# Attention phase: scratch placement of the cumulative forget gate inside the probabilities buffer, and the Vector engine's waits in the first score tiles

A Trainium2 kernel in raw Bass, reviewed for correctness before it was run.

## The reference

~~~python
import math
import jax, jax.numpy as jnp
from jax import lax
import numpy as np
D_MODEL = 1024
BATCH = 1
SEQ = 1024
DEPTH = 1
DEC_BATCH = 8
DEC_SEQ = 1
PAST_LEN = 1024
PAGE_SIZE = 128
DA_HEADS = 4
DA_QK_DIM = 64
DA_V_DIM = 2 * DA_QK_DIM
FX_HEADS = 8
FX_DIM = 64
DA_Q_COLS = DA_HEADS * 2 * DA_QK_DIM
DA_K_COLS = DA_HEADS * 2 * DA_QK_DIM
DA_V_COLS = DA_HEADS * DA_V_DIM
FX_COLS = FX_HEADS * FX_DIM
D_IN = DA_Q_COLS + DA_K_COLS + DA_V_COLS + 3 * FX_COLS + FX_HEADS
MIX_WIDTH = DA_HEADS * DA_V_DIM + FX_HEADS * FX_DIM
D_FF = 2816
CONV_W = 3
ROPE_THETA = 10000.0
Q_BLOCK = 128
NORM_EPS = 1e-6
kernel_name = "hymba_diff_fox_convffn_step"
def _rmsnorm(x, g):
    x32 = x.astype(jnp.float32)
    y = x32 * lax.rsqrt(jnp.mean(x32 * x32, axis=-1, keepdims=True) + NORM_EPS)
    return (y * g.astype(jnp.float32)).astype(x.dtype)
def _rope(x, pos):
    half = x.shape[-1] // 2
    inv = ROPE_THETA ** (-jnp.arange(half, dtype=jnp.float32) / half)
    ang = pos.astype(jnp.float32)[:, None] * inv[None, :]
    cos = jnp.cos(ang)[:, None, :]
    sin = jnp.sin(ang)[:, None, :]
    x32 = x.astype(jnp.float32)
    x1, x2 = x32[..., :half], x32[..., half:]
    return jnp.concatenate([x1 * cos - x2 * sin, x2 * cos + x1 * sin], axis=-1).astype(x.dtype)
def _project(h, w_in, b_f, pos):
    B, S, _ = h.shape
    z = h @ w_in
    o = 0
    qa = z[..., o:o + DA_Q_COLS].reshape(B, S, DA_HEADS, 2, DA_QK_DIM); o += DA_Q_COLS
    ka = z[..., o:o + DA_K_COLS].reshape(B, S, DA_HEADS, 2, DA_QK_DIM); o += DA_K_COLS
    va = z[..., o:o + DA_V_COLS].reshape(B, S, DA_HEADS, DA_V_DIM); o += DA_V_COLS
    qf = z[..., o:o + FX_COLS].reshape(B, S, FX_HEADS, FX_DIM); o += FX_COLS
    kf = z[..., o:o + FX_COLS].reshape(B, S, FX_HEADS, FX_DIM); o += FX_COLS
    vf = z[..., o:o + FX_COLS].reshape(B, S, FX_HEADS, FX_DIM); o += FX_COLS
    f_logit = z[..., o:o + FX_HEADS]
    q1 = _rope(qa[..., 0, :], pos)
    q2 = _rope(qa[..., 1, :], pos)
    ka_rot = jnp.concatenate([_rope(ka[..., 0, :], pos), _rope(ka[..., 1, :], pos)], axis=-1)
    logf = jax.nn.log_sigmoid(f_logit.astype(jnp.float32) + b_f.astype(jnp.float32))
    return q1, q2, ka_rot, va, qf, kf, vf, logf
def _causal_mask(qpos, kpos):
    return kpos[None, :] <= qpos[:, None]
def _diff_attend(q1, q2, k1, k2, v, qpos, kpos, lam):
    scale = DA_QK_DIM ** -0.5
    mask = _causal_mask(qpos, kpos)
    def probs(q, k):
        s = jnp.einsum('bqhd,bkhd->bhqk', q, k, preferred_element_type=jnp.float32) * scale
        s = jnp.where(mask, s, jnp.finfo(jnp.float32).min)
        return jax.nn.softmax(s, axis=-1)
    a = probs(q1, k1) - lam * probs(q2, k2)
    return jnp.einsum('bhqk,bkhe->bqhe', a.astype(v.dtype), v)
def _fox_attend(q, k, v, cq, ck, qpos, kpos):
    scale = FX_DIM ** -0.5
    mask = _causal_mask(qpos, kpos)
    s = jnp.einsum('bqhd,bkhd->bhqk', q, k, preferred_element_type=jnp.float32) * scale
    bias = jnp.transpose(cq, (0, 2, 1))[..., :, None] - jnp.transpose(ck, (0, 2, 1))[..., None, :]
    s = jnp.where(mask, s + bias, jnp.finfo(jnp.float32).min)
    p = jax.nn.softmax(s, axis=-1)
    return jnp.einsum('bhqk,bkhe->bqhe', p.astype(v.dtype), v)
def _prompt_attention(q1, q2, ka, va, qf, kf, vf, cf, lam):
    B, S = q1.shape[0], q1.shape[1]
    n_blocks = S // Q_BLOCK
    kpos = jnp.arange(S)
    k1, k2 = ka[..., :DA_QK_DIM], ka[..., DA_QK_DIM:]
    def block(i):
        s0 = i * Q_BLOCK
        sl = lambda a: lax.dynamic_slice_in_dim(a, s0, Q_BLOCK, axis=1)
        qpos = s0 + jnp.arange(Q_BLOCK)
        oa = _diff_attend(sl(q1), sl(q2), k1, k2, va, qpos, kpos, lam)
        of = _fox_attend(sl(qf), kf, vf, sl(cf), cf, qpos, kpos)
        return oa, of
    oa, of = lax.map(block, jnp.arange(n_blocks))
    unblock = lambda o: jnp.moveaxis(o, 0, 1).reshape(B, S, o.shape[3], o.shape[4])
    return unblock(oa), unblock(of)
def _merge(oa, of, subln_g, lam_init, w_o):
    B, S = oa.shape[0], oa.shape[1]
    oa = _rmsnorm(oa, subln_g) * (1.0 - lam_init)
    o = jnp.concatenate([oa.reshape(B, S, -1), of.reshape(B, S, -1)], axis=-1)
    return o @ w_o
def _conv_ffn(x, prev, pre_g, w_gate, w_up, conv_w, conv_b, w_down, post_g):
    h = _rmsnorm(x, pre_g)
    g = h @ w_gate
    u = h @ w_up
    S = g.shape[1]
    gp = jnp.concatenate([prev.astype(g.dtype), g], axis=1)
    c = conv_b
    for j in range(CONV_W):
        c = c + conv_w[j] * gp[:, j:j + S]
    a = jax.nn.gelu(c, approximate=True) * u
    out = a @ w_down
    return x + _rmsnorm(out, post_g), gp[:, -(CONV_W - 1):]
def setup_inputs(seed: int = 0) -> dict:
    key = jax.random.key(seed)
    ks = iter(jax.random.split(key, 40))
    f32 = jnp.float32
    nrm = lambda shape, s=1.0: jax.random.normal(next(ks), shape, f32) * s
    n_pages = PAST_LEN // PAGE_SIZE
    n_pool = (DEC_BATCH * n_pages * 5) // 4
    perm = jax.random.permutation(next(ks), n_pool)[:DEC_BATCH * n_pages]
    page_table = perm.reshape(DEC_BATCH, n_pages).astype(jnp.int32)
    return {
        "x_prompt": nrm((BATCH, SEQ, D_MODEL)),
        "x_sample": nrm((DEC_BATCH, DEC_SEQ, D_MODEL)),
        "cache_diff_k": nrm((DEPTH, n_pool, PAGE_SIZE, DA_HEADS, 2 * DA_QK_DIM)),
        "cache_diff_v": nrm((DEPTH, n_pool, PAGE_SIZE, DA_HEADS, DA_V_DIM)),
        "cache_fox_k": nrm((DEPTH, n_pool, PAGE_SIZE, FX_HEADS, FX_DIM)),
        "cache_fox_v": nrm((DEPTH, n_pool, PAGE_SIZE, FX_HEADS, FX_DIM)),
        "cache_fox_logf": jax.nn.log_sigmoid(3.0 + nrm((DEPTH, n_pool, PAGE_SIZE, FX_HEADS))),
        "state_ffn_conv": nrm((DEPTH, DEC_BATCH, CONV_W - 1, D_FF)),
        "page_table": page_table,
        "attn_pre_g": 1.0 + nrm((DEPTH, D_MODEL), 0.02),
        "w_in": nrm((DEPTH, D_MODEL, D_IN), D_MODEL ** -0.5),
        "b_f": 3.0 + nrm((DEPTH, FX_HEADS), 0.1),
        "lam_q1": nrm((DEPTH, DA_QK_DIM), 0.1),
        "lam_k1": nrm((DEPTH, DA_QK_DIM), 0.1),
        "lam_q2": nrm((DEPTH, DA_QK_DIM), 0.1),
        "lam_k2": nrm((DEPTH, DA_QK_DIM), 0.1),
        "subln_g": 1.0 + nrm((DEPTH, DA_V_DIM), 0.02),
        "w_o": nrm((DEPTH, MIX_WIDTH, D_MODEL), MIX_WIDTH ** -0.5),
        "attn_post_g": 1.0 + nrm((DEPTH, D_MODEL), 0.02),
        "ffn_pre_g": 1.0 + nrm((DEPTH, D_MODEL), 0.02),
        "w_gate": nrm((DEPTH, D_MODEL, D_FF), D_MODEL ** -0.5),
        "w_up": nrm((DEPTH, D_MODEL, D_FF), D_MODEL ** -0.5),
        "conv_w": nrm((DEPTH, CONV_W, D_FF), CONV_W ** -0.5),
        "conv_b": nrm((DEPTH, D_FF), 0.02),
        "w_down": nrm((DEPTH, D_FF, D_MODEL), D_FF ** -0.5),
        "ffn_post_g": 1.0 + nrm((DEPTH, D_MODEL), 0.02),
    }
def reference(x_prompt, x_sample, cache_diff_k, cache_diff_v, cache_fox_k, cache_fox_v,
              cache_fox_logf, state_ffn_conv, page_table, attn_pre_g, w_in, b_f,
              lam_q1, lam_k1, lam_q2, lam_k2, subln_g, w_o, attn_post_g, ffn_pre_g,
              w_gate, w_up, conv_w, conv_b, w_down, ffn_post_g):
    f32 = jnp.float32
    B, S = x_prompt.shape[0], x_prompt.shape[1]
    DB, DS = x_sample.shape[0], x_sample.shape[1]
    past_len = page_table.shape[1] * PAGE_SIZE
    pos_p = jnp.arange(S)
    pos_s = past_len + jnp.arange(DS)
    kpos_s = jnp.arange(past_len + DS)
    xp, xs = x_prompt, x_sample
    pk_a, pv_a, pk_f, pv_f, plf, pconv = [], [], [], [], [], []
    sk_a, sv_a, sk_f, sv_f, slf, sconv = [], [], [], [], [], []
    for l in range(DEPTH):
        lam_init = 0.8 - 0.6 * math.exp(-0.3 * l)
        lam = (jnp.exp(jnp.sum(lam_q1[l].astype(f32) * lam_k1[l].astype(f32)))
               - jnp.exp(jnp.sum(lam_q2[l].astype(f32) * lam_k2[l].astype(f32))) + lam_init)
        h = _rmsnorm(xp, attn_pre_g[l])
        q1, q2, ka, va, qf, kf, vf, logf = _project(h, w_in[l], b_f[l], pos_p)
        cf = jnp.cumsum(logf, axis=1)
        oa, of = _prompt_attention(q1, q2, ka, va, qf, kf, vf, cf, lam)
        xp = xp + _rmsnorm(_merge(oa, of, subln_g[l], lam_init, w_o[l]), attn_post_g[l])
        prev0 = jnp.zeros((B, CONV_W - 1, D_FF), xp.dtype)
        xp, conv_p = _conv_ffn(xp, prev0, ffn_pre_g[l], w_gate[l], w_up[l], conv_w[l],
                               conv_b[l], w_down[l], ffn_post_g[l])
        pk_a.append(ka); pv_a.append(va); pk_f.append(kf); pv_f.append(vf)
        plf.append(logf); pconv.append(conv_p)
        h = _rmsnorm(xs, attn_pre_g[l])
        q1s, q2s, kas, vas, qfs, kfs, vfs, logfs = _project(h, w_in[l], b_f[l], pos_s)
        gather = lambda c: c[l][page_table].reshape((DB, past_len) + c.shape[3:])
        ka_all = jnp.concatenate([gather(cache_diff_k).astype(kas.dtype), kas], axis=1)
        va_all = jnp.concatenate([gather(cache_diff_v).astype(vas.dtype), vas], axis=1)
        kf_all = jnp.concatenate([gather(cache_fox_k).astype(kfs.dtype), kfs], axis=1)
        vf_all = jnp.concatenate([gather(cache_fox_v).astype(vfs.dtype), vfs], axis=1)
        lf_all = jnp.concatenate([gather(cache_fox_logf).astype(f32), logfs], axis=1)
        cf_all = jnp.cumsum(lf_all, axis=1)
        oa_s = _diff_attend(q1s, q2s, ka_all[..., :DA_QK_DIM], ka_all[..., DA_QK_DIM:],
                            va_all, pos_s, kpos_s, lam)
        of_s = _fox_attend(qfs, kf_all, vf_all, cf_all[:, past_len:], cf_all, pos_s, kpos_s)
        xs = xs + _rmsnorm(_merge(oa_s, of_s, subln_g[l], lam_init, w_o[l]), attn_post_g[l])
        xs, conv_s = _conv_ffn(xs, state_ffn_conv[l], ffn_pre_g[l], w_gate[l], w_up[l],
                               conv_w[l], conv_b[l], w_down[l], ffn_post_g[l])
        sk_a.append(kas); sv_a.append(vas); sk_f.append(kfs); sv_f.append(vfs)
        slf.append(logfs); sconv.append(conv_s)
    return (xp, xs,
            jnp.stack(pk_a), jnp.stack(pv_a), jnp.stack(pk_f), jnp.stack(pv_f),
            jnp.stack(plf), jnp.stack(pconv),
            jnp.stack(sk_a), jnp.stack(sv_a), jnp.stack(sk_f), jnp.stack(sv_f),
            jnp.stack(slf), jnp.stack(sconv))
_drawn_inputs = setup_inputs
def setup_inputs(seed=0):
    import zlib
    import numpy as np
    out = dict(_drawn_inputs(seed))
    spreads = {}
    factors = {'lam_q2': 8.0,
     'subln_g': 3.59,
     'attn_post_g': 3.51,
     'ffn_pre_g': 2.781,
     'conv_b': 5.025,
     'ffn_post_g': 16.997,
     'cache_fox_logf': 2.99}
    for name, (base, spread) in spreads.items():
        noise = np.random.default_rng([zlib.crc32(name.encode()), seed]).standard_normal(out[name].shape)
        drawn = base * np.exp(spread * noise) if base else spread * noise
        out[name] = __import__('jax').numpy.asarray(drawn.astype(out[name].dtype))
    for name, factor in factors.items():
        out[name] = (out[name] * factor).astype(out[name].dtype)
    return out
~~~

## The kernel before

This version failed with a data race:

~~~text
RaceCondition: Single-core race (core 0)
WRITE(probs_55_5076) without proper synchronization with prior op READ(probs_55_5076) that updates b_gate_stored to 16, but this WRITE only waited on b_gate_stored >= 0. The prior op is SDMA packets on HWDGE queue of SP (qSPDynamicHW) engines 0,1,2,3,4,5,6,7 (#321 on engine 0).
Prior Instruction I-5446 :  SP DMACopy wait:S[b_cb_step]>=2 out=[dt.float32@gate_dram_set:[[1024, 8], [1, 1024]]] in=[dt.float32@probs_55_5076_set+1024:[[6144, 8], [1, 1024]]] queue=qSPDynamicHW mode=Copy oob_is_err=True cce_op=AluOpType.bypass single_packet=False ant_dge_precooked=True  update:S[b_gate_stored]+=16
Current Instruction I-6207 : DVE TENSOR_TENSOR_REDUCE_ADD_MIN wait:S[b_qk_done1]>=1 out=[dt.float32@probs_55_5076_set+1024:[[6144, 128], [1, 128]], dt.float32@stat_68_5440_set+1:[[64, 128], [1, 1]]] in=[dt.float32@PS_set+512:[[4096, 128], [1, 128]], dt.float32@zeros_mask_65_5437_set+896:[[1024, 128], [1, 128]], 100000000000000000000000000000000000000, -1] isa_opcode=174 verify=True op_name=TENSOR_TENSOR_REDUCE_ADD_MIN rd1_en=True subdim=0 shape=CustomDveShape.TTSS imm2=0.0 row=1 perf_max=0 stateful=False 
~~~

Parts that the change does not touch are left out, as marked.

~~~python
import math
from contextlib import ExitStack
import numpy as np
import concourse.bass as bass
from concourse import mybir
F32 = mybir.dt.float32
F32R = mybir.dt.float32r
BF16 = mybir.dt.bfloat16
I32 = mybir.dt.int32
ALU = mybir.AluOpType
ACT = mybir.ActivationFunctionType
AX = mybir.AxisListType.X
P = 128
D = 1024
KC = D // P
SEQ = 1024
NT = SEQ // P
DB = 8
TOK = SEQ + DB
THIRD = TOK // 3
PAGES = 8
PAST = PAGES * P
NPOOL = DB * PAGES * 5 // 4
MAPS = 8
HD = 64
GRP = MAPS * HD
FF = 2816
FC = FF // P
EPS = 1e-6
LAM_INIT = 0.8 - 0.6 * math.exp(0.0)
SCALE = HD ** -0.5
NEG = -1e37
THETA = 10000.0
LO_ROW = 32
QA, KA, QF, KF, VA, VF = range(6)
BLOCK_COL = {QA: 0, KA: 512, VA: 1024, QF: 1536, KF: 2048, VF: 2560}
ORDER = [QA, QF, KA, KF, VA, VF]
F_COL = 3072
C_ID, C_MASK, C_SUFFIX, C_ONES, C_HM, C_SELB, C_SIGN, C_ROPE, C_SELH = (
    0, 128, 256, 384, 512, 1024, 1032, 1040, 1040 + 9 * P)
C_END = C_SELH + MAPS * P
# ... lines 42 to 85 left out
HT_BYTES = 4 * KC * TOK
R_HI, R_LO = 0, HT_BYTES
R_ID = 2 * HT_BYTES + 512
R_SMALL = R_ID + 512
R_F = R_SMALL + 256
R_PT = R_F + 864
R_OS = R_SMALL + 1408
R_FREE = R_OS + 4 * D
R_LF = R_OS + 1024
R_WO = R_FREE + 4 * NT * D
R_ZS = R_FREE + 4 * (4 * KC * GRP + 6 * GRP + 6 * GRP + (NT + 1) * P + KC * P)
R_SCORES = R_ZS + 4 * (6 * GRP + 8 * GRP)
R_ROPE = R_ZS - 4 * (KC * P + (NT + 1) * P)
R_TMP = R_ROPE - 8 * GRP
def project(nc, io, place):
# ... lines 101 to 107 left out
    RAW = 3
# ... lines 109 to 116 left out
    KP = 4
    kpage = view(place.at(o, "k_page", KP * 2 * GRP), s=KP, n=2 * GRP)
    x_sb = [place.at(at, f"x{n}", D) for n, at in enumerate((o, o + 4 * D, R_TMP - 16 * GRP, R_TMP - 8 * GRP))]
    XS = len(x_sb)
# ... lines 121 to 132 left out
    sem = lambda n: io["ctx"].enter_context(nc.semaphore("a_" + n))
# ... lines 134 to 150 left out
    PS = io["PS"]
# ... lines 152 to 155 left out
    NS = NT + 1
# ... lines 157 to 169 left out
    with nc.Block() as block:
# ... lines 171 to 257 left out
        def _(act):
# ... lines 259 to 298 left out
            for j, (i, t) in enumerate(steps):
# ... lines 300 to 305 left out
                if t == NT:
                    act.activation(zraw[0:DB, j % 2, :], bank[LO_ROW:LO_ROW + DB, :], ACT.Copy).then_inc(evac, 1)
                elif is_rope(i, t):
                    act.activation(zraw[:, j % 2, :], bank, ACT.Copy).then_inc(evac, 1)
                else:
# ... lines 311 to 315 left out
                if t < NT:
                    def pending(i=i, t=t, j=j, slot=slot, blk=blk):
# ... lines 318 to 323 left out
                        act.dma_start(dst, zst[:, slot, :]).then_inc(stored[slot], 16)
                elif blk in outs_of:
                    def pending(i=i, blk=blk):
                        act.wait_ge(z_done, zr_count[(i + 1) * NS])
# ... lines 328 to 483 left out
VP_PLACES = ([R_FREE + 8 * GRP * s for s in range(4)]
             + [R_FREE + 4 * (4 * KC * GRP) + 8 * GRP * s for s in range(3)]
             + [8 * GRP * s for s in range(4)] + [R_WO + 4 * (4 + s) * D for s in range(4)])
VP, VP_EARLY = len(VP_PLACES), 7
def value_pages(io, place):
    slots = [place.at(at, f"v_page{s}", 2 * GRP) for s, at in enumerate(VP_PLACES)]
    if "vp_in" not in io:
        io["vp_in"] = [(io["ctx"].enter_context(io["nc"].semaphore(f"d_vp_in{s}")), 0) for s in range(VP - len(io["loads_through"]))] + io["loads_through"]
# ... lines 492 to 499 left out
def decode_constants(io, place):
    consts = place.at(R_ROPE, "consts", C_ROPE - C_SUFFIX)
    lamv = view(place.at(R_TMP, "lam_vectors", 6 * HD), v=6, n=HD)
    if "d_consts_in" not in io:
        io["d_consts_in"] = io["ctx"].enter_context(io["nc"].semaphore("d_consts_in"))
# ... lines 505 to 509 left out
def attention_inputs(io, place):
# ... lines 511 to 513 left out
    vr = view(place.at(o, "v_rows", 2 * NT * P), s=2, t=NT, n=P); o += 8 * NT * P
    probs = view(place.at(o, "probs", 6 * SEQ), s=6, n=SEQ); o += 24 * SEQ
    assert o <= R_ZS
    craw = probs[:, 2, 0:4 * P].rearrange("p (a h n) -> p a h n", a=2, h=2)
    if "b_load_in" not in io:
        io["b_load_in"] = [io["ctx"].enter_context(io["nc"].semaphore(f"b_{n}")) for n in ("load_in0", "load_in1", "consts_in")]
# ... lines 520 to 525 left out
    def load_unit(sp, u, parts=(0, 1, 2)):
# ... lines 527 to 529 left out
        for dst, src, at in [k_q_v[n] for n in parts]:
            sp.dma_start(dst, src[:, at:at + P].rearrange("(t p) c -> p t c", p=P)).then_inc(load_in[u % 2], 16)
    return qk, vr, probs, craw, load_in, consts_in, load_constants, load_unit
def decode(nc, io, place):
    ident = place.at(R_ID, "ident", P)
# ... lines 535 to 544 left out
    consts, lamv, consts_in, _ = decode_constants(io, place)
    suffix, ones = consts[:, 0:P], consts[:, P:2 * P]
    hm = consts[:, C_HM - C_SUFFIX:C_HM - C_SUFFIX + GRP]
    selb = consts[:, C_SELB - C_SUFFIX:C_SELB - C_SUFFIX + DB]
# ... lines 549 to 560 left out
    PS = io["PS"]
    DOUT, FB, MT, MC, NM, LC, OD, OF = (PS[:, n, :] for n in (0, 1, 2, 3, 4, 5, 6, 7))
    mx, mxc, l_r, coef, lam = (cols[:, n:n + 1] for n in range(5))
    lsum = cols[:, 6:8]
    sem = lambda n: io["ctx"].enter_context(nc.semaphore("d_" + n))
# ... lines 566 to 570 left out
    with nc.Block() as block:
# ... lines 572 to 593 left out
            act.wait_ge(v_step, io["D_PN"])
            act.activation(npad[0:DB, :], npad[0:DB, :], ACT.Exp).then_inc(e_done, 1)
            act.wait_ge(zeroed, 1)
            act.wait_ge(e_done, 2)
            for b in range(DB):
                act.activation(epad[:, 1, b * PAGES:(b + 1) * PAGES, b * MAPS:(b + 1) * MAPS], sc5[:, 1, b, :, :], ACT.Copy).then_inc(padded, 1)
        @block.vector
        def _(dve):
            count = [0]
            def step(ins):
                ins.then_inc(v_step, 1)
                count[0] += 1
                dve.wait_ge(v_step, count[0])
            dve.wait_ge(consts_in, 80)
            step(dve.tensor_tensor(lfpad[0:DB, :].rearrange("p (b m) -> p b m", b=DB),
                                   f_sb[0:DB, 64:72].rearrange("p (b m) -> p b m", b=1).to_broadcast([DB, DB, MAPS]),
                                   diag8[:, 0], ALU.mult))
            step(dve.tensor_tensor(prod[0:DB, 0:GRP], zs[0:DB, QA, :], zs[0:DB, KA, :], ALU.mult))
            step(dve.tensor_tensor(prod[0:DB, GRP:], zs[0:DB, QF, :], zs[0:DB, KF, :], ALU.mult))
            step(dve.tensor_reduce(snew[0:DB, :], prod[0:DB, :].rearrange("p (m c) -> p m c", c=HD), AX, ALU.add))
            step(dve.scalar_tensor_tensor(npad[0:DB, :].rearrange("p (k b m) -> p k b m", k=2, b=DB)[:, 0],
                                          snew[0:DB, 0:MAPS].rearrange("p (b m) -> p b m", b=1).to_broadcast([DB, DB, MAPS]), SCALE,
                                          diag8[:, 0], ALU.mult, ALU.mult))
            step(dve.scalar_tensor_tensor(npad[0:DB, :].rearrange("p (k b m) -> p k b m", k=2, b=DB)[:, 1],
                                          snew[0:DB, MAPS:].rearrange("p (b m) -> p b m", b=1).to_broadcast([DB, DB, MAPS]), SCALE,
                                          diag8[:, 1], ALU.mult, ALU.mult))
            assert count[0] == io["D_PADS"]
            for n in range(2):
                dve.tensor_tensor(lamv[:, 4 + n, :], lamv[:, 2 * n, :], lamv[:, 2 * n + 1, :], ALU.mult).then_inc(lam_step, 1)
            dve.wait_ge(lam_step, 2)
            dve.tensor_reduce(lsum, lamv[:, 4:6, :], AX, ALU.add).then_inc(lam_step, 1)
            dve.wait_ge(lam_step, 4)
            step(dve.tensor_scalar(lam, lsum[:, 0:1], lsum[:, 1:2], LAM_INIT, ALU.subtract, ALU.add))
            step(dve.tensor_scalar(small[:, 50:51], lam, -1.0, None, ALU.mult))
            step(dve.tensor_scalar(sck[:, 0, :], sck[:, 0, :], SCALE, None, ALU.mult))
            dve.wait_ge(fb_done, 1)
            step(dve.scalar_tensor_tensor(sck[:, 1, :], sck[:, 1, :], SCALE, FB, ALU.mult, ALU.add))
            step(dve.tensor_reduce(m1[:, :].rearrange("p (k b m) -> p k b m", k=2, b=DB)[:, 0], sc5[:, 0].rearrange("p b n m -> p b m n"), AX, ALU.max))
            step(dve.tensor_reduce(m1[:, :].rearrange("p (k b m) -> p k b m", k=2, b=DB)[:, 1], sc5[:, 1].rearrange("p b n m -> p b m n"), AX, ALU.max))
            assert count[0] == io["D_M1"]
            dve.wait_ge(mt_done, 2)
            step(dve.tensor_reduce(mx, MT[:, 0:P], AX, ALU.max))
            step(dve.tensor_tensor(mx, mx, MC[:, 0:1], ALU.max))
            step(dve.tensor_scalar(diag[:, :], ident[:, :], mx, -1.0, ALU.mult, ALU.mult))
            assert count[0] == io["D_DIAG"]
            dve.wait_ge(nm_done, 1)
            step(dve.tensor_copy(negm[:, :], NM[:, 0:P]))
            for k in range(2):
                nb = negm[:, :].rearrange("p (k b n m) -> p k b n m", k=2, b=DB, n=1)[:, k].to_broadcast([P, DB, PAGES, MAPS])
                step(dve.tensor_tensor(sc5[:, k], sc5[:, k], nb, ALU.add))
            assert count[0] == io["D_SUB"]
            step(dve.tensor_tensor(npad[0:DB, :], npad[0:DB, :], negm[0:DB, :], ALU.add))
            step(dve.tensor_scalar(npad[0:DB, :], npad[0:DB, :], 0.0, None, ALU.min))
            assert count[0] == io["D_PN"]
            dve.wait_ge(e_done, 2)
            step(dve.tensor_tensor(npad[0:DB, :].rearrange("p (k b m) -> p k b m", k=2, b=DB)[:, 0], npad[0:DB, :].rearrange("p (k b m) -> p k b m", k=2, b=DB)[:, 0], diag8[:, 0], ALU.mult))
            step(dve.tensor_tensor(npad[0:DB, :].rearrange("p (k b m) -> p k b m", k=2, b=DB)[:, 1], npad[0:DB, :].rearrange("p (k b m) -> p k b m", k=2, b=DB)[:, 1], diag8[:, 1], ALU.mult))
            for k in range(2):
                step(dve.tensor_reduce(m1[:, :].rearrange("p (k b m) -> p k b m", k=2, b=DB)[:, k], sc5[:, k].rearrange("p b n m -> p b m n"), AX, ALU.add))
            assert count[0] == io["D_L"]
            dve.wait_ge(zeroed, 1)
            for b in range(DB):
                dve.tensor_copy(epad[:, 0, b * PAGES:(b + 1) * PAGES, b * MAPS:(b + 1) * MAPS], sc5[:, 0, b, :, :]).then_inc(padded, 1)
            dve.wait_ge(lc_done, 1)
            step(dve.reciprocal(l_r, LC[:, 0:1]))
            step(dve.tensor_scalar(coef, sgn[:, 1:2], small[:, 50:51], sgn[:, 0:1], ALU.mult, ALU.add))
            step(dve.tensor_tensor(coef, coef, l_r, ALU.mult))
            dve.wait_ge(v_used, DB * PAGES)
            step(dve.scalar_tensor_tensor(gated[:, :], DOUT, coef, hm, ALU.mult, ALU.mult))
            assert count[0] == io["D_GATED"]
            dve.wait_ge(sel_done, 1)
            step(dve.tensor_copy(osamp[0:DB, 0:GRP], OD[0:DB, :]))
            step(dve.tensor_copy(osamp[0:DB, GRP:], OF[0:DB, :]))
        @block.tensor
        def _(pe):
            pe.wait_ge(consts_in, 80)
            pe.wait_ge(v_step, 1)
            fb3 = FB.rearrange("p (b n) -> p b n", b=DB)
            pe.matmul(fb3, suffix, lf[:, :, :], start=True, stop=False, skip_group_check=True)
            for d in range(1, PAGES):
                n = (PAGES - d) * MAPS
                pe.matmul(fb3[:, :, 0:n], ones, lf[:, :, d * MAPS:], start=False, stop=False, skip_group_check=True)
            pe.matmul(FB.rearrange("p (b n m) -> p b n m", b=DB, m=MAPS), ones[0:DB, :],
                      lfpad[0:DB, :].rearrange("p (b n m) -> p b n m", b=DB, n=1).to_broadcast([DB, DB, PAGES, MAPS]),
                      start=False, stop=True, skip_group_check=True).then_inc(fb_done, 1)
            pe.wait_ge(v_step, io["D_M1"])
            pe.transpose(MT[:, 0:P], m1[:, :], ident[:, :]).then_inc(mt_done, 1)
            pe.matmul(MC[:, 0:1], npad[0:DB, :], ones[0:DB, 0:1], start=True, stop=True).then_inc(mt_done, 1)
            pe.wait_ge(v_step, io["D_DIAG"])
            pe.matmul(NM[:, 0:P], ones, diag[:, :], start=True, stop=True).then_inc(nm_done, 1)
            pe.wait_ge(v_step, io["D_L"])
            pe.matmul(LC[:, 0:1], m1[:, :], ones[:, 0:1], start=True, stop=False)
            pe.matmul(LC[:, 0:1], npad[0:DB, :], ones[0:DB, 0:1], start=False, stop=True).then_inc(lc_done, 1)
            pe.wait_ge(padded, 2 * DB)
            for k, g in enumerate((VA, VF)):
                pe.matmul(DOUT[k * HD:(k + 1) * HD, :], npad[0:DB, k * HD:(k + 1) * HD], zs[0:DB, g, :], start=True, stop=False,
                          skip_group_check=True)
            for g in range(DB * PAGES):
                loaded, before = vp_in[g % VP]
                pe.wait_ge(loaded, before + 32 * (g // VP + 1))
                for k in range(2):
                    ins = pe.matmul(DOUT[k * HD:(k + 1) * HD, :], epad[:, k, g, :], vpage(g)[:, k * GRP:(k + 1) * GRP],
                                    start=False, stop=(g == DB * PAGES - 1), skip_group_check=True)
                ins.then_inc(v_used, 1)
            pe.wait_ge(v_step, io["D_GATED"])
            for k, dst in ((0, OD), (1, OF)):
                ins = pe.matmul(dst[0:DB, :], selb[k * HD:(k + 1) * HD, :], gated[k * HD:(k + 1) * HD, :], start=True, stop=True)
            ins.then_inc(sel_done, 1)
def output_weights(place):
    parts = (("wo_raw", R_WO, F32), ("wo_hi", R_WO + 4 * KC * D, F32R), ("wo_lo", R_WO, F32R))
    return [view(place.at(at, name, KC * D, dt), k=KC, n=D) for name, at, dt in parts]
def attend(nc, io, place):
    ident = place.at(R_ID, "ident", P)
    small = place.at(R_SMALL, "small", 64)
    neg_lam = small[:, 50:51]
    f_sb = place.at(R_F, "f_tmp", 3 * (NT + 1) * MAPS)
    o = 0
    kt = view(place.at(o, "k_t", 2 * SEQ), s=2, n=SEQ); o += 8 * SEQ
    qt = view(place.at(o, "q_t", 2 * SEQ), s=2, n=SEQ); o += 8 * SEQ
    at = view(place.at(o, "a_t", 3 * 2 * SEQ), s=3, m=2, k=NT, q=P); o += 24 * SEQ
    asum = view(place.at(o, "a_sum", 2 * SEQ), s=2, n=SEQ); o += 8 * SEQ
    ot = view(place.at(o, "o_transposed", 2 * P), s=2, q=P); o += 8 * P
    assert o <= R_ID
    o = R_FREE
    o_all = view(place.at(o, "o_all", NT * D), t=NT, n=D); o += 4 * NT * D
    assert o == R_WO
    qk_rows, vr, probs, craw, load_in, consts_in, _, load_unit = attention_inputs(io, place)
    o += 40 * NT * P + 24 * SEQ
    wo_raw = output_weights(place)[0]
    o = R_ZS + 4 * 6 * GRP
    zmask = place.at(o, "zeros_mask", SEQ); o += 4 * SEQ
    gate = view(place.at(o, "gate", 4 * SEQ), u=2, m=2, n=SEQ); o += 16 * SEQ
    cid = view(place.at(o, "ident_bf", 4 * P, BF16), a=2, h=2, n=P); o += 8 * P
    stat = view(place.at(o, "stat", 8 * 8), s=8, c=8); o += 256
    assert o <= 212800
    lft, csum, ones = probs[0:MAPS, 0, :], probs[0:MAPS, 1, :], probs[0:MAPS, 5, :]
    PS = io["PS"]
    sem = lambda n: io["ctx"].enter_context(nc.semaphore("b_" + n))
    consts_done, ones_done, lft_done, cb_step = map(sem, ["consts_done", "ones_done", "lft_done", "cb_step"])
    mask_in, gate_stored = map(sem, ["mask_in", "gate_stored"])
    gate_in = [sem("gate_in0"), sem("gate_in1")]
    t_done, act_evac, dve_evac, wo_in = map(sem, ["t_done", "act_evac", "dve_evac", "wo_in"])
    qk_done = [sem("qk_done0"), sem("qk_done1")]
    max_done, exp_done, l_step, a_ready, pv_done, pv_copy, back_done, o_done = map(
        sem, ["max_done", "exp_done", "l_step", "a_ready", "pv_done", "pv_copy", "back_done", "o_done"])
    UNITS = 8
    NJ = UNITS * NT
    unit = lambda J: J // NT
    tile = lambda J: J % NT
    fox = lambda J: J >= 4 * NT
    PREP = (("k", 0), ("k", 1), ("q", 0), ("q", 1))
    blocks_of = lambda t: [(c, min(4, t + 1 - c)) for c in range(0, t + 1, 4)]
    def prep_at(J):
        u, n = unit(J) + 1, tile(J) - 4
        return (u,) + PREP[n] if n >= 0 and u < UNITS else None
    turns = [(None, u, kind, half) for u, (kind, half) in ((0, p) for p in PREP)]
    for J in range(NJ + 2):
        if J < NJ and prep_at(J):
            turns.append((None,) + prep_at(J))
        if J >= 2:
            turns += [(J - 2, m, c, nblk) for m in range(1 + fox(J - 2)) for c, nblk in blocks_of(tile(J - 2))]
    on_act = [(b[2] == "q") if b[0] is None else b[1] == 0 for b in turns]
    act_count, dve_count = [0], [0]
    for x in on_act:
        act_count.append(act_count[-1] + x)
        dve_count.append(dve_count[-1] + (not x))
    t_end = [1 + max(n for n, b in enumerate(turns) if b[0] == J) for J in range(NJ)]
    p_end = [1 + max(n for n, b in enumerate(turns) if b[0] is None and b[1] == u) for u in range(UNITS)]
    s_bank, s_free, at_bank, last_in = [], [], 0, [0] * 4
    for J in range(NJ):
        w = 2 * (tile(J) // 4 + 1)
        s_bank.append(at_bank)
        s_free.append(max(last_in[at_bank:at_bank + w]))
        last_in[at_bank:at_bank + w] = [J + 1] * w
        at_bank = (at_bank + w) % 4
    def s_psum(J, m):
        n = (tile(J) + 1) * P
        w = tile(J) // 4 + 1
        first = s_bank[J] + m * w
        return PS[:, first:first + w, :].rearrange("p b c -> p (b c)")[:, 0:n]
    with nc.Block() as block:
        @block.sync
        def _(sp):
            def load_gates(u):
                for m in range(2):
                    h = 2 * (u - 4) + m
                    sp.dma_start(gate[:, u % 2, m, :], io["gate_dram"][h:h + 1, :].to_broadcast([P, SEQ])).then_inc(gate_in[u % 2], 16)
            sp.dma_start(zmask[:, SEQ - P:], io["consts"][:, C_MASK:C_MASK + P]).then_inc(mask_in, 16)
            sp.wait_ge(cb_step, 2)
            sp.dma_start(io["gate_dram"], csum).then_inc(gate_stored, 16)
            sp.wait_ge(gate_stored, 16)
            for u in range(2, UNITS):
                sp.wait_ge(t_done, p_end[u - 2])
                sp.wait_ge(pv_done, NT * (u - 1))
                load_unit(sp, u)
                if u < 4:
                    load_gates(u + 2)
                elif u < 6:
                    sp.wait_ge(max_done, 2 * NT * (u + 1))
                    load_gates(u + 2)
            for s in (1, 0):
                if s == 0:
                    sp.wait_ge(t_done, p_end[UNITS - 1])
                sp.dma_start(wo_raw[:, 4 * s:4 * s + 4, :], io["w_o"].rearrange("(k p) n -> p k n", p=P)[:, 4 * s:4 * s + 4, :]).then_inc(wo_in, 16)
            sp.wait_ge(wo_in, 32)
        @block.gpsimd
        def _(pool):
            pool.memset(zmask[:, 0:SEQ - P], 0.0).then_inc(ones_done, 1)
            pool.memset(ones, 1.0).then_inc(ones_done, 1)
        def evacuate(eng, copy, done, n):
            J = turns[n][0]
            eng.wait_ge(t_done, n + 1)
            if J is None:
                _, u, kind, half = turns[n]
                if u >= 2:
                    for m in range(2):
                        eng.wait_ge(qk_done[m], NT * (u - 1))
                copy((kt, qt)[kind == "q"][:, u % 2, half * 512:half * 512 + 512], PS[:, 4 + n % 2, :]).then_inc(done, 1)
            else:
                _, m, c, nblk = turns[n]
                if J >= 3:
                    eng.wait_ge(pv_done, J - 2)
                copy(at[:, J % 3, m, c:c + nblk, :], PS[:, 4 + n % 2, 0:nblk * P].rearrange("p (k q) -> p k q", q=P)).then_inc(done, 1)
        @block.scalar
        def _(act):
            b = 0
            act.wait_ge(consts_in, 64)
            act.activation(cid[:, :, :, :], craw, ACT.Copy).then_inc(consts_done, 1)
            def turned(to):
                nonlocal b
                while b < to:
                    if on_act[b]:
                        kind = turns[b][2]
                        evacuate(act, lambda dst, src: act.activation(dst, src, ACT.Copy, scale=SCALE if kind == "q" else 1.0), act_evac, b)
                    b += 1
            turned(len(PREP))
            for J in range(NJ + 4):
                if J < NJ:
                    for m in range(2):
                        act.wait_ge(max_done, 2 * J + m + 1)
                        p = probs[:, 2 * (J % 3) + m, 0:(tile(J) + 1) * P]
                        act.activation(p, p, ACT.Exp, bias=stat[:, J % 8, m:m + 1], scale=-1.0,
                                       accum_out=stat[:, J % 8, 2 + m:3 + m]).then_inc(exp_done, 1)
                if 2 <= J < NJ + 2:
                    turned(t_end[J - 2])
                if 3 <= J < NJ + 3 and fox(J - 3):
                    K = J - 3
                    act.wait_ge(pv_done, K + 1)
                    if K >= 4 * NT + 2:
                        act.wait_ge(back_done, K - 4 * NT - 1)
                    act.activation(ot[:, K % 2, :], PS[:, 6 + K % 2, 0:P], ACT.Copy).then_inc(pv_copy, 1)
        @block.vector
        def _(dve):
            b = 0
            steps = [0, 0]
            def step(n, s, ins):
                ins.then_inc(s, 1)
                steps[n] += 1
                dve.wait_ge(s, steps[n])
            dve.wait_ge(lft_done, 1)
            step(0, cb_step, dve.tensor_copy(lft, PS[0:MAPS, 0:2, :].rearrange("p b c -> p (b c)")))
            dve.wait_ge(ones_done, 2)
            step(0, cb_step, dve.tensor_tensor_scan(csum, ones, lft, 0.0, ALU.mult, ALU.subtract))
            def turned(to):
                nonlocal b
                while b < to:
                    if not on_act[b]:
                        evacuate(dve, dve.tensor_copy, dve_evac, b)
                    b += 1
            def maxima(J):
                u, n = unit(J), (tile(J) + 1) * P
                if J == 0:
                    dve.wait_ge(mask_in, 16)
                if fox(J) and tile(J) == 0:
                    dve.wait_ge(gate_in[u % 2], 32 * (u // 2 - 1))
                for m in range(2):
                    dve.wait_ge(qk_done[m], J + 1)
                    if J >= 3:
                        if fox(J - 3):
                            dve.wait_ge(t_done, t_end[J - 3])
                        else:
                            dve.wait_ge(a_ready, J - 2)
                    bias = gate[:, u % 2, m, 0:n] if fox(J) else zmask[:, SEQ - n:]
                    dve.tensor_tensor_reduce(probs[:, 2 * (J % 3) + m, 0:n], s_psum(J, m), bias, -1.0, -NEG * 10, ALU.add, ALU.min,
                                             stat[:, J % 8, m:m + 1]).then_inc(max_done, 1)
            def weights(J):
                st = stat[:, J % 8, :]
                n = (tile(J) + 1) * P
                dve.wait_ge(exp_done, 2 * J + 2)
                if fox(J):
                    dve.reciprocal(st[:, 4:6], st[:, 2:4]).then_inc(l_step, 1)
                    steps[1] += 1
                    return
                step(1, l_step, dve.reciprocal(st[:, 4:6], st[:, 2:4]))
                step(1, l_step, dve.scalar_tensor_tensor(st[:, 6:7], st[:, 2:3], neg_lam, st[:, 5:6], ALU.mult, ALU.mult))
                if J >= 2:
                    dve.wait_ge(t_done, t_end[J - 2])
                p0 = 2 * (J % 3)
                dve.scalar_tensor_tensor(asum[:, J % 2, 0:n], probs[:, p0 + 1, 0:n], st[:, 6:7], probs[:, p0, 0:n],
                                         ALU.mult, ALU.add).then_inc(a_ready, 1)
            def rows_out(J):
                u, t = unit(J), tile(J)
                src = PS[:, 6 + J % 2, P:2 * P]
                dst, l_r = o_all[:, t, u * P:(u + 1) * P], stat[:, J % 8, 4:6]
                if fox(J):
                    dve.wait_ge(back_done, J - 4 * NT + 1)
                    dve.wait_ge(l_step, l_count[J])
                    dve.tensor_tensor(dst.rearrange("p (m c) -> p m c", m=2), src.rearrange("p (m c) -> p m c", m=2),
                                      l_r.rearrange("p (m c) -> p m c", c=1).to_broadcast([P, 2, HD]), ALU.mult).then_inc(o_done, 1)
                else:
                    dve.wait_ge(pv_done, J + 1)
                    dve.tensor_scalar(dst, src, l_r[:, 0:1], None, ALU.mult).then_inc(o_done, 1)
            l_count = [2 * J + 2 if not fox(J) else 8 * NT + J - 4 * NT + 1 for J in range(NJ)]
            turned(len(PREP))
            for J in range(NJ + 4):
                late = J < NJ and tile(J) >= 4
                if late:
                    weights(J - 1)
                if J < NJ:
                    maxima(J)
                if 1 <= J <= NJ and not late:
                    weights(J - 1)
                if J >= 4:
                    rows_out(J - 4)
                if 2 <= J < NJ + 2:
                    turned(t_end[J - 2])
        @block.tensor
        def _(pe):
            b = 0
            for t in range(NT):
                ins = pe.transpose(PS[0:MAPS, t // 4, t % 4 * P:t % 4 * P + P], f_sb[:, t * MAPS:(t + 1) * MAPS], ident[:, :])
            ins.then_inc(lft_done, 1)
            pe.wait_ge(consts_done, 1)
            def bank():
                if b >= 2:
                    if on_act[b - 2]:
                        pe.wait_ge(act_evac, act_count[b - 1])
                    else:
                        pe.wait_ge(dve_evac, dve_count[b - 1])
                return PS[:, 4 + b % 2, :]
            def prep(u, kind, half):
                nonlocal b
                if (kind, half) == PREP[0]:
                    pe.wait_ge(load_in[u % 2], 16 * 3 * (u // 2 + 1))
                dst = bank()
                for c in range(4):
                    ins = pe.transpose(dst[:, c * P:(c + 1) * P], qk_rows[:, u % 2, (kind == "q") + 0, 4 * half + c, :], ident[:, :])
                ins.then_inc(t_done, 1)
                b += 1
            def scores(J):
                u, t = unit(J), tile(J)
                if t == 0:
                    pe.wait_ge(act_evac, act_count[p_end[u]])
                    pe.wait_ge(dve_evac, dve_count[p_end[u]])
                if s_free[J]:
                    pe.wait_ge(max_done, 2 * s_free[J])
                elif J == 0:
                    pe.wait_ge(cb_step, 1)
                halves = range(t // 4 + 1)
                width = lambda h: min(512, (t + 1) * P - h * 512)
                last = width(halves[-1])
                half_rows = [slice(0, HD), slice(HD, P)]
                for h in halves:
                    for m, r in enumerate(half_rows):
                        ins = pe.matmul(s_psum(J, m)[:, h * 512:h * 512 + width(h)], qt[r, u % 2, t * P:(t + 1) * P],
                                        kt[r, u % 2, h * 512:h * 512 + width(h)], start=True, stop=not fox(J), skip_group_check=True)
                        if h == halves[-1] and not fox(J):
                            ins.then_inc(qk_done[m], 1)
                if fox(J):
                    for h in range(2):
                        for m, r in enumerate(half_rows):
                            ins = pe.matmul(s_psum(J, m)[:, t * P:(t + 1) * P], cid[r, 0, h, :], cid[r, 1, h, :],
                                            start=False, stop=h == 1, skip_group_check=True)
                            if h:
                                ins.then_inc(qk_done[m], 1)
            def turn(J):
                nonlocal b
                t = tile(J)
                if fox(J):
                    pe.wait_ge(exp_done, 2 * J + 2)
                else:
                    pe.wait_ge(a_ready, J + 1)
                for m in range(1 + fox(J)):
                    src = probs[:, 2 * (J % 3) + m, :] if fox(J) else asum[:, J % 2, :]
                    for c, nblk in blocks_of(t):
                        dst = bank()
                        for k in range(nblk):
                            ins = pe.transpose(dst[:, k * P:(k + 1) * P], src[:, (c + k) * P:(c + k + 1) * P], ident[:, :])
                        ins.then_inc(t_done, 1)
                        b += 1
            def pv(J):
                u, t = unit(J), tile(J)
                pe.wait_ge(act_evac, act_count[t_end[J]])
                pe.wait_ge(dve_evac, dve_count[t_end[J]])
                if J >= 2:
                    pe.wait_ge(o_done, J - 1)
                if fox(J):
                    for k in range(t + 1):
                        for m in range(2):
                            c = slice(m * HD, (m + 1) * HD)
                            ins = pe.matmul(PS[c, 6 + J % 2, 0:P], vr[:, u % 2, k, c], at[:, J % 3, m, k, :],
                                            start=k == 0, stop=k == t, skip_group_check=True)
                else:
                    for k in range(t + 1):
                        ins = pe.matmul(PS[:, 6 + J % 2, P:2 * P], at[:, J % 3, 0, k, :], vr[:, u % 2, k, :],
                                        start=k == 0, stop=k == t)
                ins.then_inc(pv_done, 1)
            def turn_back(J):
                K = J - 4 * NT
# ... lines 1003 to 1017 left out
WR = 3
GATE_BANKS, UP_BANKS = (2, 3, 4), (0, 1, 5)
# ... lines 1020 to 1025 left out
def ffn_weights(io, place):
# ... lines 1027 to 1031 left out
    if "gu" not in io:
        io["gu"] = [io["ctx"].enter_context(io["nc"].semaphore("e_" + n)) for n in ("raw_in0", "raw_in1", "gu_hi", "gu_lo")]
# ... lines 1034 to 1044 left out
def merge(nc, io, place):
# ... lines 1046 to 1062 left out
    PS = io["PS"]
    sem = lambda n: io["ctx"].enter_context(nc.semaphore("c_" + n))
# ... lines 1065 to 1071 left out
    NS = NT + 1
# ... lines 1073 to 1084 left out
    A, Y, X = 0, 16, 20
    with nc.Block() as block:
# ... lines 1087 to 1185 left out
        def _(dve):
# ... lines 1187 to 1214 left out
            for t in range(NS + 2):
# ... lines 1216 to 1220 left out
                if u == NS:
                    lo(NS - 1)
                elif u >= 0:
                    m = rows(u)
                    row = x2[0:m, u % 2, :]
# ... lines 1226 to 1284 left out
def ffn(nc, io, place):
# ... lines 1286 to 1297 left out
    GW = TOK + 8
    gb = view(place.at(o, "gate", 2 * GW), s=2, t=GW); o += 8 * GW
    cbuf = view(place.at(o, "conv", 2 * TOK), s=2, t=TOK); o += 8 * TOK
    NR = 2 * DB + 4
# ... lines 1302 to 1310 left out
    OS = 4
# ... lines 1312 to 1316 left out
    PS = io["PS"]
    sem = lambda n: io["ctx"].enter_context(nc.semaphore("e_" + n))
# ... lines 1319 to 1331 left out
    NG = FC // 2
    NS = NT + 1
    PER = 3 * KC
# ... lines 1335 to 1337 left out
    EARLY = sum(third_of(t) < 2 for t in range(NS))
    FIRST = sum(third_of(t) < 1 for t in range(NS))
# ... lines 1340 to 1346 left out
    with nc.Block() as block:
# ... lines 1348 to 1416 left out
        def _(act):
# ... lines 1418 to 1422 left out
            for f in range(FC + 2):
# ... lines 1424 to 1436 left out
                for q in down_halves(f):
                    act.wait_ge(wd_in[q % 2], 16 * (q // 2 + 1))
                    if q // 4 == NG - 1:
                        act.wait_ge(up_done, FC)
                    elif q >= 4:
                        act.wait_ge(down_done, PER * (q // 4))
                    act.activation(wd_parts(q // 4)[0][:, q // 2 % 2, q % 2 * 512:q % 2 * 512 + 512], wd_raw[:, q % 2, :], ACT.Copy).then_inc(wdh, 1)
# ... lines 1444 to 1519 left out
        def _(pe):
# ... lines 1521 to 1531 left out
            def turn(t):
                pe.wait_ge(acc_done, PER * (NG - 1) + KC * (third_of(t) + 1))
                if t == 0:
                    pe.wait_ge(g_evac, 3 * FC)
                    pe.wait_ge(mul_done, 3 * FC)
                elif t == 2:
                    pe.wait_ge(tt_copy, 6)
                elif t == 3:
                    pe.wait_ge(acc_done, PER * NG)
                if t >= OS:
# ... lines 1542 to 1587 left out
_SHAPES = {
# ... lines 1589 to 1596 left out
_OUTS = [("y", (1, SEQ, D)), ("ys", (DB, 1, D)), ("o_dk", (1, 1, SEQ, 4, P)), ("o_dv", (1, 1, SEQ, 4, P)),
# ... lines 1598 to 1601 left out
_FLAT = {"y": (SEQ, D), "ys": (DB, D), "o_dk": (SEQ, GRP), "o_dv": (SEQ, GRP), "o_fk": (SEQ, GRP),
         "o_fv": (SEQ, GRP), "o_flf": (SEQ, MAPS), "o_conv": (2, FF), "o_sdk": (DB, GRP), "o_sdv": (DB, GRP),
         "o_sfk": (DB, GRP), "o_sfv": (DB, GRP), "o_sflf": (DB, MAPS), "o_sconv": (DB, 2, FF)}
_ALIAS = {"x": "x_prompt", "xs": "x_sample", "c_dk": "cache_diff_k", "c_dv": "cache_diff_v",
          "c_fk": "cache_fox_k", "c_fv": "cache_fox_v", "c_lf": "cache_fox_logf"}
def build(nc, io):
    with ExitStack() as ctx:
        io["ctx"], io["nc"] = ctx, nc
        place = Place(nc, 16544)
        io["PS"] = ctx.enter_context(nc.psum_tensor("PS", [P, 8, 512], F32))
        io["pt_sb"] = nc.alloc_sbuf_tensor_at("pt_sb", [1, DB * PAGES], I32, offset=place.base + R_PT)
        io["q_dram"] = nc.dram_tensor("q_dram", (SEQ, 2 * GRP), F32).ap()
        io["qs_dram"] = nc.dram_tensor("qs_dram", (DB, 2 * GRP), F32).ap()
        io["gate_dram"] = nc.dram_tensor("gate_dram", (MAPS, SEQ), F32).ap()
        io["x2_dram"] = nc.dram_tensor("x2_dram", (TOK, D), F32).ap()
# ... lines 1617 to 1619 left out
PHASES = [project, decode, attend, merge, ffn]
def kernel(**inputs):
# ... lines 1622 to 1625 left out
    for name, shape in _SHAPES.items():
        a = np.ascontiguousarray(inputs[name]).reshape(shape)
        arrays[f"in_{name}"] = a
        io[name] = nc.dram_tensor(f"in_{name}", a.shape, mybir.dt.from_np(a.dtype), kind="ExternalInput").ap()
    consts = shape_constants()
    arrays["in_consts"] = consts
    io["consts"] = nc.dram_tensor("in_consts", consts.shape, F32, kind="ExternalInput").ap()
    for short, name in _ALIAS.items():
        io[short] = io[name]
    for name, _ in _OUTS:
        io[name] = nc.dram_tensor(f"out_{name}", _FLAT[name], F32, kind="ExternalOutput").ap()
# ... lines 1637 to 1640 left out
~~~

## The change

The negated running sum of the forget-gate logs is built in a slot of `probs`, stored to DRAM, and later broadcast back as the score bias of the forgetting heads. The change places that sum in slot 4, which the score rotation first reaches at J = 2. The Vector engine then waits for the store before it overwrites the slot, so the first two score tiles need not wait for the DMA. A wait on the memsets is also stated at J = 0.

~~~diff
--- before.py
+++ after.py
@@ -725,9 +725,9 @@
     gate = view(place.at(o, "gate", 4 * SEQ), u=2, m=2, n=SEQ); o += 16 * SEQ
     cid = view(place.at(o, "ident_bf", 4 * P, BF16), a=2, h=2, n=P); o += 8 * P
     stat = view(place.at(o, "stat", 8 * 8), s=8, c=8); o += 256
     assert o <= 212800
-    lft, csum, ones = probs[0:MAPS, 0, :], probs[0:MAPS, 1, :], probs[0:MAPS, 5, :]
+    lft, csum, ones = probs[0:MAPS, 0, :], probs[0:MAPS, 4, :], probs[0:MAPS, 5, :]
     PS = io["PS"]
     sem = lambda n: io["ctx"].enter_context(nc.semaphore("b_" + n))
     consts_done, ones_done, lft_done, cb_step = map(sem, ["consts_done", "ones_done", "lft_done", "cb_step"])
     mask_in, gate_stored = map(sem, ["mask_in", "gate_stored"])
@@ -863,8 +863,11 @@
             def maxima(J):
                 u, n = unit(J), (tile(J) + 1) * P
                 if J == 0:
                     dve.wait_ge(mask_in, 16)
+                    dve.wait_ge(ones_done, 2)
+                elif J == 2:
+                    dve.wait_ge(gate_stored, 16)
                 if fox(J) and tile(J) == 0:
                     dve.wait_ge(gate_in[u % 2], 32 * (u // 2 - 1))
                 for m in range(2):
                     dve.wait_ge(qk_done[m], J + 1)
~~~

## The check

The check is the build for the chip, then a run in the instruction-level simulator with its race detector on. The run must end, and the outputs must be finite and agree with the reference within bounds. The ways it can end:

A. it passes
B. a data race: two accesses to the same memory (SBUF, PSUM or DRAM) that nothing orders, a PSUM bank conflict among them
C. a semaphore race: a wait that different increments can meet, or an increment or clear that is not ordered with a wait and can change what the wait sees
D. deadlock or hang: instructions wait on each other for ever, whether the build finds the cycle, the simulator stops, or the run times out
E. NaN or inf turns up in an output or on the way
F. wrong values: finite, but they differ from the reference by more than the check allows
G. a read of memory that was never written or still holds another tile's data, or an access out of bounds
H. the build refuses the kernel: no space, an operand or instruction that the hardware rules do not allow, or a check of the builder such as low-precision accumulation
I. the chip stops the program with an error

## The review, before the run

**The reported conflict.** `maxima(J)` writes slot `2 * (J % 3) + m`. J = 0 takes slots 0 and 1, J = 1 takes 2 and 3, and J = 2 takes 4 and 5. With `csum` in slot 1, the write at J = 0, m = 1 met the DMA to `gate_dram`. With `csum` in slot 4, the first overwrite is J = 2, m = 0, and `dve.wait_ge(gate_stored, 16)` precedes it in the same stream. Later users of slot 4 (J = 5, 8, ...) follow on the same engine.

**Completion count.** One DMA increments `gate_stored`, by 16. The old message shows it on SDMA engines 0 to 7. The Trainium skill's "DMA: Bandwidth & Descriptors" says only the full 16 proves the transfer finished, since unused engines' shares are posted at once. The wait asks for 16. SP waits for the same value before `load_gates`, and two waiters on a semaphore that only rises are no semaphore race.

**Deadlock.** SP issues the mask load, waits `cb_step >= 2` and stores `csum`. Both `cb_step` increments come from DVE before `turned(len(PREP))`, so long before J = 2. Nothing on SP's path to the store depends on J = 2.

**Other preliminary scratch.**
- `lft` is slot 0: DVE writes it, the scan reads it, and `step` waits for the scan before J = 0.
- `ones` is slot 5: Pool fills it, the scan reads it after `ones_done >= 2`, and J = 2, m = 1 overwrites it on DVE.
- `craw` is slot 2, columns 0 to 511. ACT reads it and raises `consts_done`, PE waits for that before any score, and `qk_done` reaches DVE before J = 1.
- No visible preliminary value used slot 4.

**The new wait at J = 0.** `ones_done` gets exactly two increments and DVE already waited for 2 before the scan. The wait is redundant and harmless, and it also covers Pool's `zmask` memset.

**Least trusted: what slot 4 held before.** The scan now writes slot 4 early, where formerly nothing did until J = 2.
- From `o += 40 * NT * P + 24 * SEQ`, `probs` spans R_FREE + 73728 to R_FREE + 98304. Slot 4 starts at R_FREE + 90112.
- R_ZS is R_FREE + 98816 and R_ROPE is 8704 below it, also R_FREE + 90112. Decode's `consts` (784 floats, 3136 bytes) therefore lies exactly under the new `csum`.
- The last visible readers are DVE with `hm`, followed by a `step` wait, and PE with `selb`, ending in `sel_done`, which DVE awaits.
- The scan also follows `lft_done`, raised by attend's PE transposes, which come after all of decode's matmuls.
- The DMA that filled `consts` is covered by `dve.wait_ge(consts_in, 80)`.
- The rest of the slot held rope tables. The rope blocks precede VA and VF in `ORDER`, and the constants load replaced the start of the same region. The omitted lines leave a small doubt about another reader there.

**Slot 1 at J = 0.** In project it held `x_sb[2]` (R_TMP − 16·GRP = R_FREE + 77824), long since consumed. The old report named only the gate DMA there.

**Gate buffers.** Units 4 and 5 fill the two halves. Units 6 and 7 wait for `max_done` of 2·8·5 = 80 and 2·8·6 = 96, the end of the previous user. The DVE waits `32 * (u // 2 - 1)` give 32, 32, 64, 64, matching two DMAs per unit.

**PSUM.** Scores rotate over banks 0 to 3 under `s_free`. J = 0 also waits `cb_step >= 1`, because `lft` is copied from banks 0 and 1. Turns use banks 4 and 5, and PV uses 6 and 7 behind `o_done`. None of this changes.

**Shapes, numerics, build.** `csum` keeps shape [8, 1024] and partitions 0 to 7, so scan, store and broadcast see the same layout, and all 8 × 1024 elements are written before the store. The scan computes the negative cumulative sum, which is the key part of the bias. The query part is constant per row and cancels in softmax. No new tensor, semaphore or operand form appears.

What remains is an unseen reader of slot 4 or a fault later in the program that the old race hid.

A 86%, B 6%, C 1%, D 1%, E 1%, F 3%, G 1%, H 0.5%, I 0.5%.

Forecast: A

## The result

The version deadlocked.

~~~text
DeadlockException: Deadlock detected!
simulate(): machine quiescent with 5 timeline(s) still parked — deadlock:
  core 0 I-5468: parked on SemWait { wait: SyncWait { sync_type: semaphore, id: 177, ant_name: Some("b_max_done"), wait_mode: sem_ge_imm, wait_value: Some(80), wait_reg: None }, receive_overhead_ns: 0 }
  core 0 I-5830: parked on SemWait { wait: SyncWait { sync_type: semaphore, id: 171, ant_name: Some("b_t_done"), wait_mode: sem_ge_imm, wait_value: Some(74), wait_reg: None }, receive_overhead_ns: 4 }
  core 0 I-6752: parked on SemWait { wait: SyncWait { sync_type: semaphore, id: 183, ant_name: Some("b_back_done"), wait_mode: sem_ge_imm, wait_value: Some(1), wait_reg: None }, receive_overhead_ns: 11 }
  core 0 I-7998: parked on SemWait { wait: SyncWait { sync_type: semaphore, id: 161, ant_name: Some("b_load_in1"), wait_mode: sem_ge_imm, wait_value: Some(144), wait_reg: None }, receive_overhead_ns: 12 }
  core 0 I-9146: parked on SemWait { wait: SyncWait { sync_type: semaphore, id: 96, ant_name: Some("barrier_Pool_Activation_PE_DVE_SP_gather"), wait_mode: sem_ge_imm, wait_value: Some(4), wait_reg: None }, receive_overhead_ns: 8 }
  Core 0: SP waits for DVE, DVE waits for PE, PE waits for SP.
  The program has branches, so an instruction said to be still to come may never run.
  Core 0: SP is stuck at I-5468 (DMACopy, kernel.py:780): b_max_done (Sem177) is 74 and must be >= 80. DVE I-18379 (ISA, kernel.py:880) would add 1, but comes 9 instructions after I-6752, where DVE is stuck; 53 more instructions would add to it.
  Core 0: DVE is stuck at I-6752 (EventSemaphore, just before kernel.py:904): b_back_done (Sem183) is 0 and must be >= 1. PE I-8011 (Matmult, kernel.py:1007) would add 1, but comes 10 instructions after I-7998, where PE is stuck; 31 more instructions would add to it.
  Core 0: PE is stuck at I-7998 (EventSemaphore, just before kernel.py:943): b_load_in1 (Sem161) is 96 and must be >= 144. SP I-5472 (DMACopy, kernel.py:531) would add 16, but comes 3 instructions after I-5468, where SP is stuck; 5 more instructions would add to it.
  Core 0: PL is stuck at I-9146 (EventSemaphore, just before kernel.py:1121): barrier_Pool_Activation_PE_DVE_SP_gather (Sem96) is 0 and must be >= 4. SP I-9143 (Drain, just before kernel.py:1092) would add 1, but comes 19 instructions after I-5468, where SP is stuck; 11 more instructions would add to it.
  ... the rest is left out
~~~

## The repair

A later version passed the same check. Against the failing version:

~~~diff
--- before.py
+++ after.py
@@ -782,21 +782,21 @@
             sp.wait_ge(cb_step, 2)
             sp.dma_start(io["gate_dram"], csum).then_inc(gate_stored, 16)
             sp.wait_ge(gate_stored, 16)
             for u in range(2, UNITS):
                 sp.wait_ge(t_done, p_end[u - 2])
                 sp.wait_ge(pv_done, NT * (u - 1))
                 load_unit(sp, u)
                 if u < 4:
                     load_gates(u + 2)
-                elif u < 6:
-                    sp.wait_ge(max_done, 2 * NT * (u + 1))
-                    load_gates(u + 2)
+                elif u >= 6:
+                    sp.wait_ge(max_done, 2 * NT * (u - 1))
+                    load_gates(u)
             for s in (1, 0):
                 if s == 0:
                     sp.wait_ge(t_done, p_end[UNITS - 1])
                 sp.dma_start(wo_raw[:, 4 * s:4 * s + 4, :], io["w_o"].rearrange("(k p) n -> p k n", p=P)[:, 4 * s:4 * s + 4, :]).then_inc(wo_in, 16)
             sp.wait_ge(wo_in, 32)
         @block.gpsimd
         def _(pool):
             pool.memset(zmask[:, 0:SEQ - P], 0.0).then_inc(ones_done, 1)
             pool.memset(ones, 1.0).then_inc(ones_done, 1)
~~~

## Why

The fault lies in the SP loop, in lines that the change left alone:

`elif u < 6:` / `sp.wait_ge(max_done, 2 * NT * (u + 1))` / `load_gates(u + 2)`

**SP.** On trip u = 4 it issues `load_unit(sp, 4)`, then waits for `max_done` ≥ 2·8·5 = 80 before `load_gates(6)`. Only on trip u = 5, after that wait, does it issue `load_unit(sp, 5)`. A count of 80 means that every maxima of unit 4, up to J = 39, is done.

**PE.** `prep_at(J)` starts preparing the next unit at tile 4, so unit 5 begins at J = 36. `prep(5, "k", 0)` waits for `load_in[1]` ≥ 16·3·(5 // 2 + 1) = 144. Units 1 and 3 have given 96. The missing 48 are the three DMAs of `load_unit(sp, 5)`, which SP has yet to issue. The message names one of them, I-5472, three instructions after SP's stuck point.

**DVE.** Trip J = 36 runs `weights(35)`, `maxima(36)`, `rows_out(32)` and then `turned(t_end[34])`. After `maxima(36)` the count is 2·37 = 74, the value reported. `rows_out(32)` waits for `back_done` ≥ 32 − 32 + 1 = 1. PE would first raise that ten instructions after its own stuck point. `maxima(37)` comes later still in DVE's stream.

So SP waits for DVE, DVE for PE, and PE for a load that stands behind SP's wait.

Even without the `back_done` wait the cycle would close. Turns before J = 36 number 20 preparations, 48 for units 0 to 3, and 4 for J = 32 and 33, making 72. Turn 72 is therefore the first preparation of unit 5. DVE must evacuate it in `turned(t_end[34])`, before `maxima(37)`. Turn 73 is the first of J = 34. ACT waits there for `t_done` ≥ 74, as reported, so ACT is a bystander held up by PE. Pool sits at a barrier that needs the others.

The wait is placed too early by construction. It asks for the end of unit 4 before issuing a load that unit 4's own trips need from J = 36 on. Trip u = 5 has the same shape: a wait for 96 (J = 47) ahead of `load_unit(sp, 6)`, needed at J = 44. That one was never reached.

**The repair.** `elif u >= 6:` with `2 * NT * (u - 1)` and `load_gates(u)` moves the gate loads of units 6 and 7 two trips later. The thresholds remain 80 and 96, so the gate half is still protected from being overwritten while unit 4 or 5 reads it. `load_unit(sp, 5)` no longer stands behind a `max_done` wait, and `load_unit(sp, 6)` stands behind none either. On trip u = 6 the earlier `pv_done` ≥ 40 already implies that the maxima up to J = 39 ran, so the remaining wait cannot hold SP up for later loads. This cures the cycle; no check is silenced. The whole printed repair serves it.

The change under review is not in the cycle. DVE's `gate_stored` wait at J = 2 had been met, since `max_done` reached 74. The repair keeps `csum` in slot 4 and passes, so the reported race was cured too.

The run before the change stopped at the race. Its SP loop is the same, so the cycle was very probably there already, but that version without the race was not run. PE's outer loop is left out, so where its first `turn_back` stands is known only from the message.

## On a chip

The chip would hang as well: each engine runs its own stream and the three semaphore waits can never be met, whatever the timing. This rests on the code and on the Trainium skill's "Debugging Trainium Hangs", which lists an unsatisfiable set of semaphore waits as a cause of kernel-level hangs; no chip run is shown.

## The review in hindsight

The review had the fatal number in hand: "Units 6 and 7 wait for `max_done` of 2·8·5 = 80 and 2·8·6 = 96, the end of the previous user." It read the wait only as protection of the gate buffer and assumed that SP could afford to stand there. It never asked what SP still had to issue behind it.

The deadlock paragraph stopped at "Nothing on SP's path to the store depends on J = 2", which covers only the new wait.

Visible lines showed the cycle. `prep_at` puts unit 5's preparation at J = 36, `prep` waits for 144, `load_unit(sp, 5)` follows the wait for 80 in the SP loop, and DVE's `turned(t_end[34])` must pass that preparation before `maxima(37)`.

The analysis of slot 4, `gate_stored` and the reused scratch held, as far as the passing version shows. The closing remark about "a fault later in the program that the old race hid" was the right suspicion, but D got 1%.

## What to carry to other kernels

When a version stopped at a race, that run tested nothing after that point, so check the later waits as if they were new. For each wait on an in-order DMA-issuing engine, list the loads queued behind it and find the earliest trip that needs one of them. If the wait's count cannot be reached until that trip has had its load, the program deadlocks. A buffer-reuse wait with the right count can still stand in the wrong place. If it is moved behind the urgent loads, the load that it guards must move with it, and the trip that needs that guarded load must be checked in turn.
